# A change to a kernel

A Trainium2 kernel in Tile. Each change is traced through the code before it is run; then its result is given, and at the end why.

## The inputs

From the reference program:

~~~python
D_MODEL = 1024
BATCH = 1
SEQ = 1024
DEPTH = 1
HEAD_DIM = 64
A_GROUPS = 12
A_WIDTH = A_GROUPS * HEAD_DIM
A_CHUNK = 128
B_BLOCKS = 12
B_WIDTH = 768
B_BLOCK_DIM = B_WIDTH // B_BLOCKS
B_CONV = 4
RG_C = 8.0
C_HEADS = 12
C_WIDTH = C_HEADS * HEAD_DIM
C_CONFIGS = ((128, 1), (512, 4), (2048, 16))
ATT_BLOCK = 128
N_BUCKETS = 32
MAX_DISTANCE = 2048
N_BRANCH = 3
D_FF = 2816
FFN_CONV = 3
EPS = 1e-6
NEG_INF = -1e30
IN_COLS = 2 * A_WIDTH + 2 * B_WIDTH + 3 * C_WIDTH + N_BRANCH * D_MODEL
kernel_name = "hybrid_gated_parallel_mixers"
_first_inputs = setup_inputs
~~~

The reference program's inputs, by name, type and shape:

~~~text
x: float32 [1, 1024, 1024]
c: float32 [1, 1024]
w_ada: float32 [1, 1024, 6144]
b_ada: float32 [1, 6144]
norm1: float32 [1, 1024]
w_in: float32 [1, 1024, 8448]
a_ln: float32 [1, 768]
a_ws: float32 [1, 12, 128, 128]
a_bs: float32 [1, 12, 128]
b_conv_w: float32 [1, 4, 768]
b_conv_b: float32 [1, 768]
b_wa: float32 [1, 12, 64, 64]
b_ba: float32 [1, 768]
b_wx: float32 [1, 12, 64, 64]
b_bx: float32 [1, 768]
b_lam: float32 [1, 768]
rel_table: float32 [32, 12]
p_a: float32 [1, 768, 1024]
p_b: float32 [1, 768, 1024]
p_c: float32 [1, 768, 1024]
w_out: float32 [1, 1024, 1024]
norm2: float32 [1, 1024]
f_wgate: float32 [1, 1024, 2816]
f_wup: float32 [1, 1024, 2816]
f_conv_w: float32 [1, 3, 2816]
f_conv_b: float32 [1, 2816]
f_wdown: float32 [1, 2816, 1024]
final_norm: float32 [1024]
~~~

## The kernel

This version passes the check below. Parts that the changes do not touch are left out, as marked.

~~~python
import math
from contextlib import ExitStack
import numpy as np
import concourse.bass as bass
import concourse.tile as tile
from concourse import mybir
from concourse._compat import with_exitstack
from concourse.masks import make_identity
F32 = mybir.dt.float32
F32R = mybir.dt.float32r
BF16 = mybir.dt.bfloat16
AF = mybir.ActivationFunctionType
OP = mybir.AluOpType
PSUM = bass.MemoryType.PSUM
DRAM = bass.MemoryType.DRAM
P = 128
S = 1024
D = 1024
KD = D // P
NT = S // P
HALF = 512
W = 768
KW = W // P
NH = 12
# ... lines 25 to 27 left out
EPS = 1e-6
COL = dict(au=0, av=768, bx=1536, bg=2304, cq=3072, ck=3840, cv=4608, z=5376)
RW = 384
CSPLIT = 4
# ... lines 32 to 41 left out
def shape_constants():
# ... lines 43 to 46 left out
    add = np.zeros((2, RW), np.float32)
    for cfg, (ok, dil) in enumerate(((near, 1), (near | hop, 4))):
        bucket = _t5_bucket(np.maximum(delta, 0) * dil)
        onehot[bucket[ok], cfg, np.arange(RW)[ok]] = 1.0
        add[cfg] = np.where(ok, 0.0, BIG)
    add[1] += np.where(near & hop, -math.log(2.0), 0.0).astype(np.float32)
    return {"k_onehot": onehot, "k_add": np.ascontiguousarray(np.broadcast_to(add[None], (P, 2, RW)))}
def bcast_rows(ap, parts, n):
    return bass.AP(tensor=ap.tensor, offset=ap.offset, ap=[[0, parts], [1, n]])
@with_exitstack
def trunk(ctx: ExitStack, tc: tile.TileContext, I: dict, out: bass.AP, dbg=None):
    nc = tc.nc
    pe, act, dve, pool = nc.tensor, nc.scalar, nc.vector, nc.gpsimd
    for n in ("w_ada", "b_ada", "norm1", "w_in", "a_ln", "a_ws", "a_bs", "b_conv_w", "b_conv_b", "b_wa", "b_ba",
              "b_wx", "b_bx", "b_lam", "p_a", "p_b", "p_c", "w_out", "norm2", "f_wgate", "f_wup", "f_conv_w",
              "f_conv_b", "f_wdown", "x"):
        I[n] = I[n][0]
    x = I["x"]
    const = ctx.enter_context(tc.tile_pool(name="const", bufs=1))
    dram = ctx.enter_context(tc.tile_pool(name="dram", bufs=1, space=DRAM))
    ring = ctx.enter_context(tc.tile_pool(name="ring", bufs=1))
# ... lines 68 to 78 left out
    z_scr = {n: rows_scr(n, KW) for n in ("au", "bx", "bg")}
    qk_scr = {n: [dram.tile(sh, F32, name=f"{n}{h}_scr") for h in range(NH)]
              for n, sh in (("q", [2, 2, HD, S]), ("k", [2, HD, S]))}
    g_scr = rows_scr("g", 3 * KD)
    o_scr = {b: rows_scr(f"o{b}", KW) for b in "abc"}
    x2_scr = rows_scr("x2", NT)
    ff_scr = rows_scr("ff", KF)
    def rstd_of(ms, eps_, pl):
        t = pl.tile([P, 1], F32, name="rstd", tag="rstd", bufs=4)
        pool.tensor_scalar(t, ms, eps_, None, op0=OP.add)
        pool.tensor_tensor(t, t, mhalf[:, :1], op=OP.pow)
        return t
    def split_to(h, l, src, l_eng, h_eng=None):
        if h_eng is dve:
            dve.tensor_copy(h, src)
        else:
            act.activation(h, src, AF.Copy)
        l_eng.tensor_tensor(l, src, h.bitcast(F32), op=OP.subtract)
    def kview(w, c0, n, r0=0, r1=None):
        return w[r0:r1, c0:c0 + n].rearrange("(k p) c -> p k c", p=P)
    def raw_tile(view, shape):
        raw = ring.tile([P] + shape, F32, tag="raw", bufs=4, name="raw")
        nc.sync.dma_start(raw, view)
        return raw
    def ring_split(src, shape, l_eng):
        h = ring.tile([P] + shape, F32R, tag="wh", bufs=8, name="wh")
        l = ring.tile([P] + shape, F32R, tag="wl", bufs=8, name="wl")
        split_to(h, l, src, l_eng)
        return h, l
# ... lines 108 to 154 stand in the diff
            j = 0
            for k in range(4):
                th, tl = tcomb[tn][k]
                for a, b in ((wh, th), (wh, tl), (wl, th)):
# ... lines 159 to 165 stand in the diff
            pass
    def unit_ts(gb, tcomb, views, ot):
        raws = [raw_tile(v, [4, 256]) for v in views]
# ... lines 169 to 176 stand in the diff
                    banks[t2][bk] = gb()
                if outs[t2] is None:
                    outs[t2] = ot()
                for i in range(2):
                    t = 2 * t2 + i
                    sl = slice(t * P, t * P + P)
                    j = 0
                    for k in range(4):
                        th, tl = tcomb[tn][k]
                        wh, wl = wc[k // 2]
                        for a, b in ((th, wh), (th, wl), (tl, wh)):
                            pe.matmul(banks[t2][bk][:, 256 * i:256 * i + 256], a[:, sl], b[:, k % 2, :],
# ... lines 189 to 195 stand in the diff
    def gb1(bk=None):
        return pp.tile([P, HALF], F32, tag="g", bufs=6, name="g")
    def mb1():
# ... lines 199 to 227 stand in the diff
        pool.memset(rows, 0.0)
        r0 = 0
        for n_, ap in parts:
            nc.gpsimd.dma_start(rows[r0:r0 + ap.shape[0]], ap)
            at[n_] = r0
            r0 += ap.shape[0]
        return rows
    def vec(n_):
        return I[n_].rearrange("(k p) -> k p", p=P)
    def taps(n_):
        return I[n_].rearrange("j (k p) -> (j k) p", p=P)
    rows0 = row_block([("b_ada", vec("b_ada")), ("norm1", vec("norm1")), ("norm2", vec("norm2")),
                       ("b_conv_w", taps("b_conv_w")), ("b_conv_b", vec("b_conv_b")), ("b_ba", vec("b_ba")),
                       ("b_bx", vec("b_bx")), ("b_lam", vec("b_lam"))], "rows0")
    rows1 = row_block([("f_conv_w", taps("f_conv_w")), ("f_conv_b", vec("f_conv_b")), ("a_bs", I["a_bs"])], "rows1")
    act.activation(crow, crow, AF.Silu)
    pt = mb1()
    pe.transpose(pt[:, :8], crow, ident[:8, :8])
    cond = const.tile([P, 8], F32, name="cond")
    dve.tensor_copy(cond, pt[:, :8])
    cols = []
    for rows in (rows0, rows1):
        pt = mb1()
        pe.transpose(pt[:, :P], rows, ident)
        col = const.tile([P, P], F32, name=f"cols{len(cols)}")
        dve.tensor_copy(col, pt[:, :P])
        cols.append(col)
# ... lines 255 to 258 left out
    def ada_part(pl, third, q):
        acc = pl.tile([P, 256], F32, tag="adaa", bufs=1, name="adaa")
        col = third * D + 256 * q
        for kh in range(2):
            wt = raw_tile(kview(I["w_ada"], col, 256, 512 * kh, 512 * kh + 512), [4, 256])
            for i in range(4):
                k = 4 * kh + i
                if k == 0:
                    dve.tensor_scalar(acc, wt[:, i], cond[:, k:k + 1], None, op0=OP.mult)
                else:
                    dve.scalar_tensor_tensor(acc, wt[:, i], cond[:, k:k + 1], acc, op0=OP.mult, op1=OP.add)
        return acc
    def ada_cols(pl, dst, third, q):
        acc = ada_part(pl, third, q)
        pt = mb1()
        for j in range(2):
            pe.matmul(pt[:, j:j + 1], acc[:, j * P:(j + 1) * P], ones[:, 0:1], start=True, stop=True)
        dve.tensor_tensor(dst[:, 2 * q:2 * q + 2], pt[:, 0:2], c0("b_ada", 8 * third + 2 * q, 2), op=OP.add)
    def rms(xt, pl, junk):
        ms = pl.tile([P, 1], F32, tag="ms", bufs=4, name="ms")
        act.activation(junk, xt, AF.Square, scale=1.0 / math.sqrt(D), accum_out=ms)
        return rstd_of(ms, EPS, pl)
    mod1 = const.tile([P, 2, 8], F32, name="mod1")
    mod2 = const.tile([P, 2, 8], F32, name="mod2")
    def scale_cols(mod, norm, q):
# ... lines 284 to 301 stand in the diff
        for k in range(1, KD):
            dve.scalar_tensor_tensor(acc, early[third, q, k], cond[:, k:k + 1], acc, op0=OP.mult, op1=OP.add)
        pt = mb1()
# ... lines 305 to 318 stand in the diff
            for i in range(4):
# ... lines 320 to 357 stand in the diff
                    post(m, j + i)
                    continue
                if post:
                    post(m)
                nc.scalar.dma_start(dst[j + i], m.rearrange("p a b -> p (a b)"))
            if between:
                between.pop(0)()
    def func(f, scale=1.0):
        return lambda m: act.activation(m, m, f, scale=scale)
    def project_rows(j):
        cc = [512 * j, 512 * j + 256]
        dsts = [(v_scr, COL["cv"], c, None) if c < W else (av_scr, COL["av"], c - W, AF.Gelu_apprx_tanh) for c in cc]
        views = [kview(I["w_in"], col + c, 256, 512 * kh, 512 * kh + 512)
                 for (_, col, c, _) in dsts for kh in range(2)]
        outs = unit_ts(gb1, tcomb, views, ot2)
        for t2 in range(2):
            for m, (dst, _, c, f) in zip(outs[t2], dsts):
                if f:
                    act.activation(m, m, f)
                for h in range(2):
                    r0 = h * HALF + 2 * t2 * P
                    nc.scalar.dma_start(dst[r0:r0 + 2 * P, c:c + 256].rearrange("(a p) c -> p a c", p=P),
                                        m[:, h].rearrange("p (a c) -> p a c", a=2))
    def bias_tables(pl):
        onehot = pl.tile([NB, 2, RW], F32, name="onehot")
        nc.gpsimd.dma_start(onehot, I["k_onehot"])
        rel = pl.tile([NB, NH], F32, name="rel")
        nc.gpsimd.dma_start(rel, I["rel_table"])
        relx = pl.tile([NB, NH, NB], F32, name="relx")
        dve.tensor_scalar(relx, rel[:, :, None].to_broadcast([NB, NH, NB]), -1.0, None, op0=OP.mult)
        for cfg in range(2):
            addt = pl.tile([P, RW], F32, tag="addt", bufs=2, name="addt")
            nc.gpsimd.dma_start(addt, I["k_add"][:, cfg, :])
            for g in range(3):
# ... lines 392 to 394 left out
                t = pl.tile([P, RW], F32, tag="btab", bufs=2, name="btab")
                dve.tensor_tensor(t, pt[:, :RW], addt, op=OP.add)
                nc.scalar.dma_start(b_scr[cfg * NH + 4 * g:cfg * NH + 4 * g + 4, :]
                                    .rearrange("h (i u) -> (h i) u", u=RW), t)
    def recurrence_consts(rg):
        lam = c0("b_lam", 0, KW)
        sp = rg.tile([P, KW], F32, name="sp")
# ... lines 402 to 405 left out
        dve.tensor_scalar(sp, zz, 0.0, None, op0=OP.max)
        dve.tensor_tensor(zz, zz, lam, op=OP.min)
        act.activation(zz, zz, AF.Exp)
        dve.tensor_scalar(w2, zz, 2.0, None, op0=OP.add)
# ... lines 410 to 412 left out
        dve.tensor_scalar(zz, w2, 2.0 / 19, 2.0 / 17, op0=OP.mult, op1=OP.add)
        for j in range(15, 0, -2):
            dve.tensor_tensor(zz, zz, w2, op=OP.mult)
            dve.tensor_scalar(zz, zz, 2.0 / j, None, op0=OP.add)
        dve.tensor_tensor(zz, zz, w_, op=OP.mult)
        dve.tensor_tensor(sp, sp, zz, op=OP.add)
        spp = rg.tile([P, KW], F32, name="spp")
        spn = rg.tile([P, KW], F32, name="spn")
        dve.tensor_scalar(spp, sp, 8.0, None, op0=OP.mult)
        dve.tensor_scalar(spn, sp, -8.0, None, op0=OP.mult)
        return spp, spn
    def recurrence(rg, ct, spp, spn):
# ... lines 425 to 429 left out
        nc.sync.dma_start(xp[:, 3:], z_scr["bx"][ct])
        bd = rg.tile([P, 2, P], F32, tag="bd", bufs=1, name="bd")
        pool.memset(bd, 0.0)
        for g, wn in enumerate(("b_wa", "b_wx")):
            for b in range(2):
                nc.sync.dma_start(bd[64 * b:64 * b + 64, g, 64 * b:64 * b + 64], I[wn][2 * ct + b])
        xv = rt("xv", "xv")[:, :S]
        dve.tensor_scalar(xv, xp[:, 3:], c0("b_conv_w", 3 * KW + ct), c0("b_conv_b", ct), op0=OP.mult, op1=OP.add)
        for j in range(3):
            dve.scalar_tensor_tensor(xv, xp[:, j:j + S], c0("b_conv_w", j * KW + ct), xv, op0=OP.mult, op1=OP.add)
        rr = rt("rr", "rr")[:, :S]
        ii = rt("ii", "ii")[:, :S]
        for g, (dst, bn) in enumerate(((rr, "b_ba"), (ii, "b_bx"))):
            for h in range(2):
                pt = mb1()
                pe.matmul(pt, bd[:, g, :], xv[:, HALF * h:HALF * h + HALF], start=True, stop=True)
                act.activation(dst[:, HALF * h:HALF * h + HALF], pt, AF.Sigmoid, bias=c0(bn, ct))
        aa = rt("xp", "aa")[:, :S]
        th = rt("th", "th")[:, :S]
        act.activation(aa, rr, AF.Exp, scale=spn[:, ct:ct + 1])
        act.activation(th, rr, AF.Tanh, scale=spp[:, ct:ct + 1])
        dve.tensor_tensor(rr, aa, aa, op=OP.mult)
        dve.scalar_tensor_tensor(th, rr, 1.0, th, op0=OP.add, op1=OP.mult)
# ... lines 453 to 457 left out
        dve.tensor_tensor_scan(hs, aa, xv, 0.0, op0=OP.mult, op1=OP.add)
        gg = rt("rr", "gg")[:, :S]
        nc.sync.dma_start(gg, z_scr["bg"][ct])
        dve.tensor_tensor(gg, gg, hs, op=OP.mult)
        nc.sync.dma_start(o_scr["b"][ct], gg)
    def spatial_gating(sg):
        stats = sg.tile([P, NT, 2], F32, name="stats")
        for t in range(NT):
            row = sg.tile([P, D], F32, tag="vs", bufs=1, name="row")[:, :W]
# ... lines 467 to 472 left out
            rs = rstd_of(mv[:, 1:2], EPS, sg)
            pool.tensor_copy(stats[:, t, 0:1], mv[:, 0:1])
            pool.tensor_copy(stats[:, t, 1:2], rs)
# ... lines 476 to 479 left out
        for ct in range(KW):
            rows = slice(ct * P, ct * P + P)
            wr = sg.tile([P, 2, P], F32, tag="wr", bufs=1, name="wr")
            nc.sync.dma_start(wr, I["a_ws"][2 * ct:2 * ct + 2].rearrange("g t s -> t g s"))
# ... lines 484 to 490 left out
            nc.sync.dma_start(lnb, bcast_rows(I["a_ln"][rows], P, P))
            vs = sg.tile([P, NT, P], F32, tag="vs", bufs=1, name="vs")
            nc.sync.dma_start(vs, av_scr[:, rows].rearrange("(t p) c -> p t c", p=P))
            for t in range(NT):
                dve.tensor_scalar(vs[:, t, :], vs[:, t, :], stats[:, t, 0:1], stats[:, t, 1:2], op0=OP.subtract,
                                  op1=OP.mult)
            dve.tensor_tensor(vs, vs, lnb[:, None, :].to_broadcast([P, NT, P]), op=OP.mult)
            uu = sg.tile([P, S], F32, tag="uu", bufs=1, name="uu")
            nc.sync.dma_start(uu, z_scr["au"][ct])
            sv = sg.tile([P, NT, P], F32, tag="sv", bufs=1, name="sv")
            for i in range(2):
                pt = mb1()
                pe.matmul(pt, wst[:, i, :], vs[:, :, HD * i:HD * i + HD], start=True, stop=True)
                act.activation(sv[:, :, HD * i:HD * i + HD], pt.rearrange("p (n c) -> p n c", c=HD), AF.Identity,
                               bias=c1("a_bs", 2 * ct + i))
            for h in range(2):
                pt = mb1()
                for n in range(4):
                    pe.transpose(pt[:, n * P:(n + 1) * P], sv[:, 4 * h + n, :], ident)
                sl = slice(HALF * h, HALF * h + HALF)
                dve.tensor_tensor(uu[:, sl], uu[:, sl], pt, op=OP.mult)
            nc.sync.dma_start(o_scr["a"][ct], uu)
    g_rows = {2: dram.tile([1, D], F32, name="g1_scr"), 5: dram.tile([1, D], F32, name="g2_scr")}
    def ada_row(pl, third, q, bank):
        row = pl.tile([1, 256], F32, tag="grow", bufs=1, name="grow")
        c = third * D + q * 256
        nc.sync.dma_start(row, I["b_ada"][c:c + 256].rearrange("(o n) -> o n", o=1))
        acc = ada_part(pl, third, q)
        pt = bank()
        pe.matmul(pt[0:1, :256], ones[:, 0:1], acc, start=True, stop=True)
        dve.tensor_tensor(row, row, pt[0:1, :256], op=OP.add)
# ... lines 522 to 528 stand in the diff
        recurrence(rg, 0, spp, spn)
        for j in range(3):
            project_rows(j)
            recurrence(rg, 1 + j, spp, spn)
        project(COL["au"], z_scr["au"], func(AF.Gelu_apprx_tanh))
        recurrence(rg, 4, spp, spn)
        recurrence(rg, 5, spp, spn)
    with tc.tile_pool(name="sg", bufs=1) as sg, tc.tile_pool(name="hl", bufs=1) as hlp:
        def store_heads(name, ix, j, t):
            for i in range(2):
                nc.scalar.dma_start(qk_scr[name][2 * j + i][ix], t[HD * i:HD * i + HD, :])
        def parts(m, scale, eng):
            mf = m.rearrange("p a b -> p (a b)")
            h = hlp.tile([P, S], F32R, tag="hl", bufs=2, name="hl")
            act.activation(h, mf, AF.Copy, scale=scale)
            h = h.bitcast(F32)
            if scale == 1.0:
                eng.tensor_tensor(mf.bitcast(F32R), mf, h, op=OP.subtract)
            else:
                eng.scalar_tensor_tensor(mf.bitcast(F32R), mf, scale, h, op0=OP.mult, op1=OP.subtract)
            return h, mf
        def post_q(m, j):
            for c, src in enumerate(parts(m, -0.125, dve)):
                store_heads("q", (1, c), j, src)
                dst = hlp.tile([P, S], F32, tag="hl", bufs=2, name="hlp")
                act.activation(dst.rearrange("p (t r i) -> p t r i", t=NT, r=4),
                               src.rearrange("p (t i r) -> p t r i", t=NT, r=4), AF.Copy)
                store_heads("q", (0, c), j, dst)
        def post_k(m, j):
            for c, src in enumerate(parts(m, 1.0, pool)):
                store_heads("k", (c,), j, src)
        project(COL["z"], g_scr, func(AF.Sigmoid), j1=4)
        spatial_gating(sg)
        project(COL["cq"], None, post_q)
        project(COL["ck"], None, post_k)
    hd_s = ctx.enter_context(ExitStack())
    hd = hd_s.enter_context(tc.tile_pool(name="hd", bufs=1))
    with tc.tile_pool(name="ad", bufs=1) as ad:
        def late(a):
            third, q = (4, 3, 2)[a // 4], a % 4
            if third == 2:
                ada_row(ad, 2, q, mb1)
            else:
                ada_cols(ad, mod2[:, 4 - third, :], third, q)
        project(COL["z"], g_scr, func(AF.Sigmoid), [lambda a=a: (late(a), late(a + 1)) for a in range(0, 12, 2)], 4, 16)
        for q in range(2):
            scale_cols(mod2, "norm2", q)
    def load_head(h):
        def tl():
            return hd.tile([P, 2, S], F32R, tag="qk", bufs=2, name="qk") if h % 2 == 0 else \
                wk.tile([P, 2, S], F32R, tag="ot", bufs=2, name="qk")
        qq, kk = tl(), tl()
        nc.gpsimd.dma_start(qq, qk_scr["q"][h].rearrange("a c b s -> (c b) a s"))
        for i in range(2):
            nc.gpsimd.dma_start(kk[HD * i:HD * i + HD], qk_scr["k"][h].rearrange("c b s -> b c s"))
        qp, qn, kh, kl = qq[:, 0], qq[:, 1], kk[:, 0], kk[:, 1]
        bt = hd.tile([P, 2, 256], F32, tag="bt", bufs=2, name="bt")
        for cfg in range(2):
            row = b_scr[cfg * NH + h:cfg * NH + h + 1, :]
            for q in range(4):
                if cfg == 0:
                    src = bass.AP(tensor=row.tensor, offset=row.offset + 127 - q, ap=[[RW - 4, 32], [1, 256]])
                else:
                    src = bass.AP(tensor=row.tensor, offset=row.offset + 127 - 32 * q, ap=[[RW - 1, 32], [1, 256]])
                nc.sync.dma_start(bt[32 * q:32 * q + 32, cfg, :], src)
        return qp, qn, kh, kl, bt
    project(COL["z"], g_scr, func(AF.Sigmoid), (), 16, 20)
    head0 = load_head(0)
    project(COL["z"], g_scr, func(AF.Sigmoid), (), 20, 3 * KD)
    x1.close()
    ps1.close()
    ps2 = ctx.enter_context(ExitStack())
    pq = ps2.enter_context(tc.tile_pool(name="ps2", bufs=1, space=PSUM))
    ps2a = ctx.enter_context(ExitStack())
    pqa = ps2a.enter_context(tc.tile_pool(name="ps2a", bufs=1, space=PSUM, side="right"))
    def gbank(name="g"):
        return pq.tile([P, HALF], F32, tag="g", bufs=2, name=name)
    def tbank(name="t"):
        return pq.tile([P, HALF], F32, tag="t", bufs=2, name=name)
    def sbank(name="s"):
        return pqa.tile([P, HALF], F32, tag="s", bufs=2, name=name)
    def obank(name="o"):
        return pqa.tile([P, HALF], F32, tag="o", bufs=2, name=name)
    mp_s = ctx.enter_context(ExitStack())
    mrg = [mp_s.enter_context(tc.tile_pool(name=f"mrg{h}", bufs=1, side="right")) for h in range(2)]
    mp = mp_s.enter_context(tc.tile_pool(name="mp", bufs=1, side="right"))
    merged = [mp.tile([P, S], F32, tag="m", bufs=8, name="m") for _ in range(KD)]
    def oT(h):
        return mrg[h].tile([P, HALF], F32R, tag="oT", bufs=2 * KW, name="oT")
    def load_branch(b, h, ks):
        res = {}
        for k in ks:
            hh, ll = oT(h), oT(h)
            raw = ll.bitcast(F32)
            nc.sync.dma_start(raw, o_scr[b][k][:, HALF * h:HALF * h + HALF])
# ... lines 624 to 626 left out
    MORDER = [(0, 0), (1, 0), (0, 1), (1, 1)] + [(c, h) for c in range(2, 6) for h in range(2)] \
        + [(6, 0), (7, 0), (6, 1), (7, 1)]
    def merge(b, zi, emit, xs, then=None, k0=0, k1=KW, chunk=6):
# ... lines 630 to 632 left out
        def load(co):
            gate = raw_tile(g_scr[zi * KD + co], [S])
# ... lines 635 to 638 left out
        order = [(0, 0), (0, 1), (1, 0), (1, 1)] * (b == "a") + MORDER[4 * (b == "a"):]
        for at_, (co, h) in enumerate(order):
# ... lines 641 to 643 left out
            gate, ws = loaded[co]
# ... lines 645 to 647 left out
            for k in range(n):
                wh, wl = ws[k // g]
                xh, xl = xs[k0 + k, h]
# ... lines 651 to 662 left out
        dve.tensor_tensor(gate, pt, gate, op=OP.mult)
        pool.tensor_tensor(merged[co][:, sl], merged[co][:, sl], gate, op=OP.add)
    def load_values(ap, hp):
        rows = slice(P * hp, P * hp + P)
        v1 = ap.tile([P, NT, P], F32, tag="v1", bufs=2, name="v1")
# ... lines 668 to 674 left out
    def head_steps(ap, h, pairs):
# ... lines 676 to 684 left out
        def logits(s_):
# ... lines 686 to 705 left out
            for cfg, idx, of, n in todo:
                dve.tensor_tensor_reduce(out=pm[:, of:of + n], in0=sb[:, of:of + n], in1=bt[:, cfg, 256 - n:],
                                         scale=1.0, scalar=3e38, op0=OP.add, op1=OP.min,
                                         accum_out=stt[:, cfg, 0, idx:idx + 1])
                act.activation(pm[:, of:of + n], pm[:, of:of + n], AF.Exp, scale=-1.0,
                               bias=stt[:, cfg, 0, idx:idx + 1], accum_out=stt[:, cfg, 1, idx:idx + 1])
# ... lines 712 to 781 left out
        for s_ in range(7):
            yield h + DQ * s_, lambda s_=s_: logits(s_)
        yield h + DQ * 6 + 0.02, factors
        for s_ in range(7):
# ... lines 786 to 799 left out
    with tc.tile_pool(name="att", bufs=1) as ap, tc.manual_schedule(engines={mybir.EngineType.PE}):
        pairs, xlast = {}, {}
        fill = filler()
        steps = [(t, 1, f) for h in range(NH) for t, f in head_steps(ap, h, pairs)]
# ... lines 804 to 806 left out
        for _, _, f in sorted(steps, key=lambda x_: x_[:2]):
            f()
        for _ in fill:
# ... lines 810 to 819 left out
        raw = raw_tile(kview(I["p_c"], 256 * q, 256, CSPLIT * P, W), [KW - CSPLIT, 256])
        pc.append(ring_split(raw, [KW - CSPLIT, 256], (dve, pool)[q % 2]))
    for h in range(2):
        for co in range(KD):
            nc.sync.dma_start(mhl[co][h][1].bitcast(F32), g_scr[2 * KD + co][:, HALF * h:HALF * h + HALF])
    for h in range(2):
        for co in range(KD):
            sl = slice(HALF * h, HALF * h + HALF)
# ... lines 828 to 830 left out
            for k in range(KW - CSPLIT):
                wh, wl = pc[co // 2]
                xh, xl = xlast[CSPLIT + k, h]
                for a_, b_ in ((wh, xh), (wh, xl), (wl, xh)):
# ... lines 835 to 837 left out
            tmp = ring_tmp([HALF])
            dve.tensor_tensor(tmp, pt, ml.bitcast(F32), op=OP.mult)
            dve.tensor_tensor(tmp, merged[co][:, sl], tmp, op=OP.add)
            split_to(mh, ml, tmp, pool)
    mp_s.close()
    xc2p = x2s.enter_context(tc.tile_pool(name="xc2", bufs=1, side="right"))
    xc2 = {n: xc2m for n in mtag}
    xc2.update({n: xc2p for n in ("B11", "B21", "T1")})
    with tc.tile_pool(name="xh", bufs=1, side="right") as xh_:
        gl_s = ctx.enter_context(ExitStack())
        gl = gl_s.enter_context(tc.tile_pool(name="gl", bufs=1))
        g1b = gl.tile([P, D], F32, name="g1b")
        nc.sync.dma_start(g1b, bcast_rows(g_rows[2], P, D))
        tcomb2 = {n: [None] * 4 for n in ("B11", "B21", "B22", "T1", "T2", "T3", "T4")}
        xlow = [None] * KD
        for h in range(2):
            x2 = [gl.tile([P, D], F32, tag="x2", bufs=4, name="x2") for _ in range(4)]
            for i in range(4):
                nc.scalar.dma_start(x2[i], x[(4 * h + i) * P:(4 * h + i + 1) * P, :])
            for c in range(4):
                cs = slice(256 * c, 256 * c + 256)
                ws = []
                for kh in range(2):
                    raw = raw_tile(kview(I["w_out"], 256 * c, 256, 512 * kh, 512 * kh + 512), [4, 256])
                    ws += [ring_split(raw[:, 2 * p:2 * p + 2, :], [2, 256], (dve, pool)[p]) for p in range(2)]
                for i in range(4):
                    pt = gbank("go")
                    j = 0
                    for k in range(KD):
                        wh, wl = ws[k // 2]
                        mh, ml = mhl[k][h]
                        sl = slice(i * P, i * P + P)
                        for a_, b_ in ((mh, wh), (mh, wl), (ml, wh)):
                            pe.matmul(pt[:, :256], a_[:, sl], b_[:, k % 2, :], start=(j == 0), stop=(j == 3 * KD - 1))
                            j += 1
                    tmp = ring_tmp([256])
                    dve.tensor_tensor(tmp, pt[:, :256], g1b[:, cs], op=OP.mult)
                    dve.tensor_tensor(x2[i][:, cs], x2[i][:, cs], tmp, op=OP.add)
            for i in range(4):
                t = 4 * h + i
                nc.scalar.dma_start(x2_scr[t], x2[i])
                rs = rms(x2[i], gl, gl.tile([P, D], BF16, tag="junk", bufs=1, name="junk"))
                dve.tensor_scalar(x2[i], x2[i], rs, None, op0=OP.mult)
            def mod_t(k, dst):
# ... lines 882 to 884 left out
                if k % 2:
                    act.activation(dst, pt, AF.Identity, scale=mod2[:, 0, k:k + 1], bias=mod2[:, 1, k:k + 1])
                else:
                    dve.tensor_scalar(dst, pt, mod2[:, 0, k:k + 1], mod2[:, 1, k:k + 1], op0=OP.mult, op1=OP.add)
            if h == 0:
                for k in range(KD):
                    xlow[k] = xslot(xc2, "B22" if k >= 4 else "T4", F32, "xlow")
                    mod_t(k, xlow[k])
                    block(tcomb2, xc2, "B21" if k >= 4 else "B11", k % 4, xlow[k])
            else:
                b12, b22 = [[xh_.tile([P, HALF], F32, tag="xhi", bufs=8, name="xhi") for _ in range(4)]
                            for _ in range(2)]
                t1 = [xslot(xc2, "T3", F32, "t1") for _ in range(4)]
                t2 = [xslot(xc2, "B22", F32, "t2") for _ in range(4)]
                sub = lambda o_, a_, b_: dve.tensor_tensor(o_, a_, b_, op=OP.subtract)
                for kk in range(4):
                    mod_t(kk, b12[kk])
                    mod_t(kk + 4, b22[kk])
                    sub(t1[kk], b12[kk], xlow[kk])
                    block(tcomb2, xc2, "T1", kk, t1[kk], (dve, pool)[kk % 2])
                    sub(t2[kk], b22[kk], t1[kk])
                for kk in range(4):
                    block(tcomb2, xc2, "T2", kk, t2[kk], (dve, pool)[kk % 2])
                    sub(b12[kk], b22[kk], b12[kk])
                for kk in range(4):
                    block(tcomb2, xc2, "T3", kk, b12[kk], (dve, pool)[kk % 2])
                    sub(t2[kk], t2[kk], xlow[kk + 4])
                for n, src in (("T4", t2), ("B22", b22)):
                    for kk in range(4):
                        block(tcomb2, xc2, n, kk, src[kk], pool)
        gl_s.close()
    ps2.close()
    ps3 = ctx.enter_context(ExitStack())
    p3 = {bk: ps3.enter_context(tc.tile_pool(name=f"ps3{bk}", bufs=1, space=PSUM, side=side))
          for bk, side in (("x", "right"), ("z", "left"))}
    def gb3(bk="z"):
        pl = "x" if bk in "xy" else "z"
        return p3[pl].tile([P, HALF], F32, tag="g", bufs=4, name="g3")
    g2p = ctx.enter_context(tc.tile_pool(name="g2p", bufs=1))
    g2b = g2p.tile([P, D], F32, name="g2b")
    with tc.tile_pool(name="ff", bufs=1) as ff:
        for f0 in range(0, KF, 2):
            gp = [ff.tile([P, S + 2], F32, tag="gp", bufs=3, name="gp") for _ in range(2)]
# ... lines 928 to 936 stand in the diff
                    next(unit)
                    next(unit)
            run(gate)
            ys = []
            for i in range(2):
                y = ff.tile([P, S], F32, tag="y", bufs=2, name="y")
                ft = f0 + i
                dve.tensor_scalar(y, gp[i][:, 2:], c1("f_conv_w", 2 * KF + ft), c1("f_conv_b", ft), op0=OP.mult,
                                  op1=OP.add)
                for j in range(2):
                    dve.scalar_tensor_tensor(y, gp[i][:, j:j + S], c1("f_conv_w", j * KF + ft), y, op0=OP.mult,
                                             op1=OP.add)
                act.activation(y, y, AF.Gelu_apprx_tanh)
                ys.append(y)
            run(upper)
            for i in range(2):
                uf = up[i].rearrange("p a b -> p (a b)")
                dve.tensor_tensor(uf, uf, ys[i], op=OP.mult)
                nc.scalar.dma_start(ff_scr[f0 + i], uf)
            if f0 < 8:
                ada_row(ff, 5, f0 // 2, gb3)
        nc.sync.dma_start(g2b, bcast_rows(g_rows[5], P, D))
    ps3.close()
    p4 = ctx.enter_context(tc.tile_pool(name="ps4", bufs=1, space=PSUM))
    dn = ctx.enter_context(tc.tile_pool(name="dn", bufs=1))
    accs = [dn.tile([P, D], F32, tag="acc", bufs=NT, name="acc") for _ in range(NT)]
    lo, hi = slice(0, HALF), slice(HALF, D)
# ... lines 964 to 966 left out
    def dn_load(f, n):
        fr, wr = [[None, None] for _ in range(n)], [[None, None] for _ in range(n)]
        for half, s_ in enumerate((lo, hi)):
            for i in range(n):
                r = xslot(xc2, ("B11", "B21")[half], F32, "fr")
                nc.sync.dma_start(r, ff_scr[f + i][:, s_])
                fr[i][half] = r
                w = xslot(xc2, ("T1", "T2")[half], F32, "wr")
                nc.sync.dma_start(w, I["f_wdown"][(f + i) * P:(f + i + 1) * P, s_])
                (dve, pool)[i % 2].tensor_tensor(w, w, g2b[:, s_], op=OP.mult)
                wr[i][half] = w
        return fr, wr
    def t_split(src, l_eng):
        h, l = xslot(xc2, "T3", name="th"), xslot(xc2, "T4", name="tl")
        split_to(h, l, src, l_eng)
        return h, l
    def tblocks(fr):
        b = []
        for kk in range(2):
            b.append((fr[kk][0], fr[kk][1], fr[kk + 2][0], fr[kk + 2][1]))
        yield "B11", [t_split(x_[0], pool) for x_ in b]
        yield "B21", [t_split(x_[2], pool) for x_ in b]
        def tmp():
            return xslot(xc2, "B22", F32, "tt")
        t1 = [tmp() for _ in b]
        for t, x_ in zip(t1, b):
            dve.tensor_tensor(t, x_[1], x_[0], op=OP.subtract)
        yield "T1", [t_split(t, pool) for t in t1]
        t2 = [tmp() for _ in b]
        for t, u, x_ in zip(t2, t1, b):
            dve.tensor_tensor(t, x_[3], u, op=OP.subtract)
        yield "T2", [t_split(t, pool) for t in t2]
        yield "B22", [t_split(x_[3], pool) for x_ in b]
        t3 = [tmp() for _ in b]
        for t, x_ in zip(t3, b):
            dve.tensor_tensor(t, x_[3], x_[1], op=OP.subtract)
        yield "T3", [t_split(t, pool) for t in t3]
        t4 = [tmp() for _ in b]
        for t, u, x_ in zip(t4, t2, b):
            dve.tensor_tensor(t, x_[2], u, op=OP.subtract)
        yield "T4n", [t_split(t, pool) for t in t4]
    def wblocks(wr):
        b = []
        for kk in range(2):
            b.append((wr[kk][0], wr[kk + 2][0], wr[kk][1], wr[kk + 2][1]))
        sp = lambda s, e: ring_split(s, [HALF], e)
        yield [sp(x_[0], pool) for x_ in b]
        yield [sp(x_[1], pool) for x_ in b]
        def tmp():
            return ring.tile([P, HALF], F32, tag="raw", bufs=4, name="wt")
        s1 = [tmp() for _ in b]
        for t, x_ in zip(s1, b):
            pool.tensor_tensor(t, x_[2], x_[3], op=OP.add)
        yield [sp(t, dve) for t in s1]
        s2 = [tmp() for _ in b]
        for t, u, x_ in zip(s2, s1, b):
            pool.tensor_tensor(t, u, x_[0], op=OP.subtract)
        yield [sp(t, dve) for t in s2]
        s4 = [tmp() for _ in b]
        for t, u, x_ in zip(s4, s2, b):
            dve.tensor_tensor(t, x_[1], u, op=OP.subtract)
        yield [sp(t, dve) for t in s4]
        s3 = [tmp() for _ in b]
        for t, x_ in zip(s3, b):
            pool.tensor_tensor(t, x_[0], x_[2], op=OP.subtract)
        yield [sp(t, dve) for t in s3]
        yield [sp(x_[3], dve) for x_ in b]
    STEPS = (("x", 0, lo), ("y", 0, lo), ("z", 4, hi), ("x", 4, lo), ("z", 4, lo), ("x", 4, hi), ("x", 0, hi))
    def xb():
        return p4.tile([P, HALF], F32, tag="x", bufs=4, name="xb")
    def zb():
        return p4.tile([P, HALF], F32, tag="z", bufs=4, name="zb")
    CH = KF // 4
    for ch in range(CH):
# ... lines 1041 to 1043 left out
        banks = {}
        for (tn, ts_), ws, (bk, dt, dsl) in zip(tblocks(fr), wblocks(wr), STEPS):
# ... lines 1046 to 1061 left out
    fnb = ring.tile([P, D], F32, tag="raw", bufs=4, name="fnb")
    nc.sync.dma_start(fnb, bcast_rows(I["final_norm"], P, D))
    for t in range(NT):
        for dh, dsl in enumerate((lo, hi)):
# ... lines 1066 to 1068 left out
            for f_, w_ in zip(fs, wl_):
                th, tl = f_[t // 4]
                wh, wl = w_[dh]
# ... lines 1072 to 1077 left out
        rs = rms(accs[t], dn, xc2p.tile([P, D], BF16, tag="T1", bufs=8, name="junk"))
# ... lines 1079 to 1098 left out
~~~

## The check

Each version is built for the chip and then run in the instruction-level simulator with its race detector on. The run must end, and the outputs must be finite and agree with the reference within bounds. A version can fail by a data race, a semaphore race, a deadlock, NaN or inf, wrong values, a read of memory that it has not written, or a refusal by the build. The simulator fills memory that was never written with NaN and refuses most reads of bytes that still belong to an earlier tile. Tile gives a tile its slot at its first write; tiles of one tag take their slots in the order in which the code first writes them, while other ready work may be reordered; a deadlock over slots is found when the kernel is built.

## Change 1, to the kernel above

~~~diff
--- before.py
+++ after.py
@@ -108,47 +108,44 @@
     def ring_tmp(shape):
         return ring.tile([P] + shape, F32, tag="st", bufs=3, name="st")
     def weight_combos(a11, a12, a21, a22, shape, engs=(pool, dve, pool, dve), l_engs=(dve, pool)):
+        src = {"A11": a11, "A12": a12, "A22": a22}
+        formed = {"S1": (a21, OP.add, a22), "S2": ("S1", OP.subtract, a11), "S3": (a11, OP.subtract, a21),
+                  "S4": (a12, OP.subtract, "S2")}
         j = [0]
-        def sp(src):
+        def get(name):
+            if name not in src:
+                x_, op, y_ = formed[name]
+                s_ = src[name] = ring_tmp(shape)
+                engs[int(name[1]) - 1].tensor_tensor(s_, src.get(x_) if isinstance(x_, str) else x_,
+                                                     src.get(y_) if isinstance(y_, str) else y_, op=op)
             j[0] += 1
-            return ring_split(src, shape, l_engs[j[0] % len(l_engs)])
-        yield "A11", sp(a11)
-        yield "A12", sp(a12)
-        s1 = ring_tmp(shape)
-        engs[0].tensor_tensor(s1, a21, a22, op=OP.add)
-        yield "S1", sp(s1)
-        s2 = ring_tmp(shape)
-        engs[1].tensor_tensor(s2, s1, a11, op=OP.subtract)
-        yield "S2", sp(s2)
-        s3 = ring_tmp(shape)
-        engs[2].tensor_tensor(s3, a11, a21, op=OP.subtract)
-        yield "S3", sp(s3)
-        yield "A22", sp(a22)
-        s4 = ring_tmp(shape)
-        engs[3].tensor_tensor(s4, a12, s2, op=OP.subtract)
-        yield "S4", sp(s4)
+            return ring_split(src[name], shape, l_engs[j[0] % len(l_engs)])
+        return get
     ORDER = (("A11", "B11", "x"), ("A12", "B21", "y"), ("S1", "T1", "z"), ("S2", "T2", "x"), ("S3", "T3", "x"),
              ("A22", "T4", "w"), ("S4", "B22", "z"))
-    def unit_evac(step, banks, m0, m1):
-        if step == 0:
+    EARLY_ORDER = (ORDER[0], ORDER[2], ORDER[1]) + ORDER[3:]
+    def unit_evac(wn, banks, m0, m1):
+        if wn == "A11":
             act.activation(m0[0], banks["x"], AF.Copy)
-        elif step == 1:
+        elif wn == "A12":
             dve.tensor_tensor(m0[0], banks["y"], m0[0], op=OP.add)
-        elif step == 3:
+        elif wn == "S2":
             act.activation(m0[1], banks["x"], AF.Copy)
-        elif step == 4:
+        elif wn == "S3":
             act.activation(m1[0], banks["x"], AF.Copy)
             dve.tensor_tensor(m1[1], banks["z"], m1[0], op=OP.add)
-        elif step == 5:
+        elif wn == "A22":
             dve.tensor_tensor(m1[0], m1[0], banks["w"], op=OP.subtract)
-        elif step == 6:
+        elif wn == "S4":
             dve.tensor_tensor(m0[1], banks["z"], m0[1], op=OP.add)
-    def unit_ws(gb, tcomb, v0, v1, m0, m1):
-        r0 = raw_tile(v0, [KD, P])
-        r1 = raw_tile(v1, [KD, P])
+    def unit_raw(v0, v1):
+        return raw_tile(v0, [KD, P]), raw_tile(v1, [KD, P])
+    def unit_ws(gb, tcomb, raws, m0, m1, order=ORDER):
+        r0, r1 = raws
         banks = {}
-        wc = weight_combos(r0[:, :4, :], r0[:, 4:, :], r1[:, :4, :], r1[:, 4:, :], [4, P])
-        for step, ((wn, (wh, wl)), (_, tn, bk)) in enumerate(zip(wc, ORDER)):
+        get = weight_combos(r0[:, :4, :], r0[:, 4:, :], r1[:, :4, :], r1[:, 4:, :], [4, P])
+        for wn, tn, bk in order:
+            wh, wl = get(wn)
             fresh = bk not in banks
             if fresh:
                 banks[bk] = gb(bk)
@@ -159,7 +156,7 @@
                     pe.matmul(banks[bk], a[:, k, :], b, start=(fresh and j == 0), stop=(j == 11),
                               skip_group_check=True)
                     j += 1
-            unit_evac(step, banks, m0, m1)
+            unit_evac(wn, banks, m0, m1)
             yield
     def run(unit):
         for _ in unit:
@@ -169,8 +166,8 @@
         parts = [weight_combos(*[r[:, 2 * p:2 * p + 2, :] for r in raws], [2, 256]) for p in range(2)]
         banks = [{}, {}]
         outs = [None, None]
-        for step, (_, tn, bk) in enumerate(ORDER):
-            wc = [next(g)[1] for g in parts]
+        for wn, tn, bk in ORDER:
+            wc = [g(wn) for g in parts]
             for t2 in range(2):
                 fresh = bk not in banks[t2]
                 if fresh:
@@ -189,7 +186,7 @@
                                       start=(fresh and i == 0 and j == 0), stop=(j == 11), skip_group_check=True)
                             j += 1
                 m0, m1 = outs[t2]
-                unit_evac(step, banks[t2], (m0[:, 0], m0[:, 1]), (m1[:, 0], m1[:, 1]))
+                unit_evac(wn, banks[t2], (m0[:, 0], m0[:, 1]), (m1[:, 0], m1[:, 1]))
         return outs
     ps1 = ctx.enter_context(ExitStack())
     pp = ps1.enter_context(tc.tile_pool(name="ps1", bufs=1, space=PSUM))
@@ -199,29 +196,37 @@
         return pp.tile([P, HALF], F32, tag="m", bufs=2, name="m")
     x1 = ctx.enter_context(ExitStack())
     xc = {n: x1.enter_context(tc.tile_pool(name=f"xc1{n}", bufs=1, side="right"))
-          for n in ("B11", "B21", "T1", "B22", "T4", "T3", "T2")}
+          for n in ("B11", "B21", "T1", "B22", "T4", "T3")}
+    wk_s = ctx.enter_context(ExitStack())
+    wk = wk_s.enter_context(tc.tile_pool(name="wk", bufs=1))
+    def ot2():
+        t = wk.tile([P, 2, 2, HALF], F32, tag="ot", bufs=2, name="ot")
+        return t[:, 0], t[:, 1]
     def xslot(pl, tag, dt=F32R, name="xs"):
         return (pl[tag] if isinstance(pl, dict) else pl).tile([P, HALF], dt, tag=tag, bufs=8, name=name)
     st = ctx.enter_context(ExitStack())
     init = st.enter_context(tc.tile_pool(name="init", bufs=1))
     crow = init.tile([8, P], F32, name="crow")
     nc.scalar.dma_start(crow, I["c"].rearrange("o (k p) -> (o k) p", p=P))
+    xh_s = ctx.enter_context(ExitStack())
+    xh = xh_s.enter_context(tc.tile_pool(name="xh", bufs=1, side="right"))
     early = {}
-    xr = {}
-    for q, third, tag in ((0, 1, "T2"), (0, 0, "T3"), (1, 1, "B22"), (1, 0, "T1")):
-        if tag == "B22":
-            xr = {(k, 0): xslot(xc, "T4", F32, "xr") for k in range(KD)}
-        if True:
+    def load_early(q):
+        for third, tag in ((1, "T3"), (0, "B22")):
             for k in range(KD):
                 w = xslot(xc, tag, F32, "adaw")
                 c = third * D + q * HALF
                 nc.sync.dma_start(w, I["w_ada"][k * P:(k + 1) * P, c:c + HALF])
                 early[third, q, k] = w
+    load_early(0)
     xts = []
     for t in range(NT):
-        xt = init.tile([P, D], F32, tag="xt", bufs=8, name="xt")
+        xt = (init if t < 4 else xh).tile([P, D], F32, tag="xt", bufs=4, name="xt")
         nc.sync.dma_start(xt, x[t * P:(t + 1) * P, :])
         xts.append(xt)
+    first = [unit_raw(kview(I["w_in"], COL["bx"] + j * P, P), kview(I["w_in"], COL["bx"] + (j + 1) * P, P))
+             for j in (0, 2)]
+    load_early(1)
     at = {}
     def row_block(parts, name):
         rows = init.tile([P, P], F32, name=name)
@@ -284,18 +289,14 @@
         sl = slice(4 * q, 4 * q + 4)
         dve.scalar_tensor_tensor(mod[:, 0, sl], mod[:, 0, sl], 1.0, c0(norm, 4 * q, 4), op0=OP.add, op1=OP.mult)
     tcomb = {n: [None] * 4 for n in ("B11", "B21", "B22", "T1", "T2", "T3", "T4")}
-    def block(tco, pl, name, kk, src, l_eng=pool, h_eng=None):
-        h, l = xslot(pl, name), xslot(pl, name)
+    def block(tco, pl, name, kk, src, l_eng=pool, h_eng=None, pair=False):
+        if pair:
+            hl = pl[name].tile([P, 2, HALF], F32R, tag=name, bufs=4, name="xs")
+            h, l = hl[:, 0], hl[:, 1]
+        else:
+            h, l = xslot(pl, name), xslot(pl, name)
         split_to(h, l, src, l_eng, h_eng)
         tco[name][kk] = (h, l)
-    def token_combos(tco, pl, kk, b11, b12, b21, b22, steps=("T1", "T2", "T3", "T4"), eng=None):
-        e = eng or dve
-        t1, t2, t3, t4 = [ring_tmp([HALF]) for _ in range(4)]
-        e.tensor_tensor(t1, b12, b11, op=OP.subtract)
-        e.tensor_tensor(t2, b22, t1, op=OP.subtract)
-        e.tensor_tensor(t3, b22, b12, op=OP.subtract)
-        e.tensor_tensor(t4, t2, b21, op=OP.subtract)
-        return dict(T1=t1, T2=t2, T3=t3, T4=t4)
     def early_cols(dst, third, q):
         acc = ring_tmp([HALF])
         dve.tensor_scalar(acc, early[third, q, 0], cond[:, 0:1], None, op0=OP.mult)
@@ -305,14 +306,24 @@
         for j in range(4):
             pe.matmul(pt[:, j:j + 1], acc[:, j * P:(j + 1) * P], ones[:, 0:1], start=True, stop=True)
         dve.tensor_tensor(dst[:, 4 * q:4 * q + 4], pt[:, 0:4], c0("b_ada", 8 * third + 4 * q, 4), op=OP.add)
-    for q in range(2):
+    def early_mod(q):
         early_cols(mod1[:, 0, :], 1, q)
         early_cols(mod1[:, 1, :], 0, q)
         scale_cols(mod1, "norm1", q)
+    def modulate(eng, dst, src, k):
+        if eng is act:
+            act.activation(dst, src, AF.Identity, scale=mod1[:, 0, k:k + 1], bias=mod1[:, 1, k:k + 1])
+        else:
+            eng.tensor_scalar(dst, src, mod1[:, 0, k:k + 1], mod1[:, 1, k:k + 1], op0=OP.mult, op1=OP.add)
+    early_mod(0)
+    xr = {}
+    for k in range(0, KD, 2):
+        pair = xc["T4"].tile([P, 2, HALF], F32, tag="T4", bufs=4, name="xr")
+        xr[k, 0], xr[k + 1, 0] = pair[:, 0], pair[:, 1]
     for h in range(2):
         for i in range(4):
             t = 4 * h + i
-            rs = rms(xts[t], init, init.tile([P, D], BF16, tag="junk", bufs=2, name="junk"))
+            rs = rms(xts[t], init, init.tile([P, D], BF16, tag="junk", bufs=1, name="junk"))
             dve.tensor_scalar(xts[t], xts[t], rs, None, op0=OP.mult)
         for k in range(KD):
             pt = gb1()
@@ -320,38 +331,66 @@
                 pe.transpose(pt[:, i * P:(i + 1) * P], xts[4 * h + i][:, k * P:(k + 1) * P], ident)
             if h:
                 if k % 2 == 0:
-                    pair = init.tile([P, 2, HALF], F32, tag="xt", bufs=8, name="xr1")
+                    pair = init.tile([P, 2, HALF], F32, tag="xt", bufs=4, name="xr1")
                 xr[k, h] = pair[:, k % 2]
-            if k % 2 and h:
-                act.activation(xr[k, h], pt, AF.Identity, scale=mod1[:, 0, k:k + 1], bias=mod1[:, 1, k:k + 1])
+            if k >= 4:
+                act.activation(xr[k, h], pt, AF.Copy)
+                continue
+            modulate(act if k % 2 else dve, xr[k, h], pt, k)
+            if h == 0:
+                block(tcomb, xc, "B11", k, xr[k, 0], (dve, pool)[k % 2])
             else:
-                dve.tensor_scalar(xr[k, h], pt, mod1[:, 0, k:k + 1], mod1[:, 1, k:k + 1], op0=OP.mult, op1=OP.add)
-            if h == 0:
-                block(tcomb, xc, "B21" if k >= 4 else "B11", k % 4, xr[k, 0], (dve, pool)[k % 2])
+                t1 = ring_tmp([HALF])
+                dve.tensor_tensor(t1, xr[k, 1], xr[k, 0], op=OP.subtract)
+                block(tcomb, xc, "T1", k, t1, (dve, pool)[k % 2])
+    xh_s.close()
+    xc["T2"] = x1.enter_context(tc.tile_pool(name="xc1T2", bufs=1, side="right"))
+    ms_ = [ot2(), ot2()]
+    units = [unit_ws(gb1, tcomb, r, (m0[:, 0], m0[:, 1]), (m1[:, 0], m1[:, 1]), EARLY_ORDER)
+             for r, (m0, m1) in zip(first, ms_)]
+    for _ in range(2):
+        for u in units:
+            next(u)
+    early_mod(1)
+    b11, b12 = [[xr[k, h] for k in range(4)] for h in range(2)]
+    b21, b22 = [[xr[k, h] for k in range(4, KD)] for h in range(2)]
     for kk in range(4):
-        b11, b12, b21, b22 = xr[kk, 0], xr[kk, 1], xr[kk + 4, 0], xr[kk + 4, 1]
-        t1 = ring_tmp([HALF])
-        dve.tensor_tensor(t1, b12, b11, op=OP.subtract)
-        block(tcomb, xc, "T1", kk, t1, (pool, dve)[kk % 2])
-        block(tcomb, xc, "B22", kk, b22, pool)
-        dve.tensor_tensor(b12, b22, b12, op=OP.subtract)
-        dve.tensor_tensor(b22, b12, b11, op=OP.add)
-        block(tcomb, xc, "T2", kk, b22, dve)
-        t4 = ring_tmp([HALF])
-        dve.tensor_tensor(t4, b22, b21, op=OP.subtract)
-        block(tcomb, xc, "T3", kk, b12, dve, dve)
-        block(tcomb, xc, "T4", kk, t4, pool)
+        modulate(dve, b21[kk], b21[kk], kk + 4)
+        block(tcomb, xc, "B21", kk, b21[kk], (pool, dve)[kk % 2])
+    for u in units:
+        next(u)
+    for kk in range(4):
+        modulate(act if kk % 2 else dve, b22[kk], b22[kk], kk + 4)
+        dve.tensor_tensor(b12[kk], b22[kk], b12[kk], op=OP.subtract)
+        t2 = ring_tmp([HALF])
+        dve.tensor_tensor(t2, b12[kk], b11[kk], op=OP.add)
+        block(tcomb, xc, "T2", kk, t2, (pool, dve)[kk % 2])
+        t4 = init.tile([P, HALF], F32, name="t4") if kk == 3 else b21[kk]
+        dve.tensor_tensor(t4, t2, b21[kk], op=OP.subtract)
+        b21[kk] = t4
+    for u in units:
+        next(u)
+    for kk in range(4):
+        block(tcomb, xc, "T3", kk, b12[kk], (pool, dve)[kk % 2])
+    for u in units:
+        next(u)
+    for kk in range(4):
+        block(tcomb, xc, "T4", kk, b21[kk], (pool, dve)[kk % 2], pair=True)
+    for u in units:
+        next(u)
+    for kk in range(4):
+        block(tcomb, xc, "B22", kk, b22[kk], (pool, dve)[kk % 2])
+    for u in units:
+        run(u)
     st.close()
-    wk_s = ctx.enter_context(ExitStack())
-    wk = wk_s.enter_context(tc.tile_pool(name="wk", bufs=1))
-    def ot2():
-        t = wk.tile([P, 2, 2, HALF], F32, tag="ot", bufs=2, name="ot")
-        return t[:, 0], t[:, 1]
+    for j, mm in enumerate(ms_):
+        for i, m in enumerate(mm):
+            nc.scalar.dma_start(z_scr["bx"][2 * j + i], m.rearrange("p a b -> p (a b)"))
     def project(col, dst, post, between=(), j0=0, j1=KW):
         between = list(between)
         for j in range(j0, j1, 2):
             m0, m1 = ot2()
-            run(unit_ws(gb1, tcomb, kview(I["w_in"], col + j * P, P), kview(I["w_in"], col + (j + 1) * P, P),
+            run(unit_ws(gb1, tcomb, unit_raw(kview(I["w_in"], col + j * P, P), kview(I["w_in"], col + (j + 1) * P, P)),
                         (m0[:, 0], m0[:, 1]), (m1[:, 0], m1[:, 1])))
             for i, m in enumerate((m0, m1)):
                 if dst is None:
@@ -522,7 +561,7 @@
         nc.sync.dma_start(g_rows[third][:, q * 256:q * 256 + 256], row)
     with tc.tile_pool(name="bt", bufs=1) as btp:
         bias_tables(btp)
-        project(COL["bx"], z_scr["bx"], None)
+        project(COL["bx"], z_scr["bx"], None, (), 4)
     project(COL["bg"], z_scr["bg"], func(AF.Gelu_apprx_tanh))
     with tc.tile_pool(name="rg", bufs=1) as rg:
         spp, spn = recurrence_consts(rg)
@@ -928,9 +967,9 @@
             for g in gp:
                 pool.memset(g[:, :2], 0.0)
             up = [ff.tile([P, 2, HALF], F32, tag="up", bufs=3, name="up") for _ in range(2)]
-            gate = unit_ws(gb3, tcomb2, kview(I["f_wgate"], f0 * P, P), kview(I["f_wgate"], (f0 + 1) * P, P),
+            gate = unit_ws(gb3, tcomb2, unit_raw(kview(I["f_wgate"], f0 * P, P), kview(I["f_wgate"], (f0 + 1) * P, P)),
                            *[(g[:, 2:2 + HALF], g[:, 2 + HALF:]) for g in gp])
-            upper = unit_ws(gb3, tcomb2, kview(I["f_wup"], f0 * P, P), kview(I["f_wup"], (f0 + 1) * P, P),
+            upper = unit_ws(gb3, tcomb2, unit_raw(kview(I["f_wup"], f0 * P, P), kview(I["f_wup"], (f0 + 1) * P, P)),
                             *[(u[:, 0], u[:, 1]) for u in up])
             if f0 == 0:
                 for unit in (gate, upper):
~~~

### Trace

1. Hunks in order.
- `weight_combos` changes from a generator to a closure `get(name)`. It touches `st` (3 slots), `wh`/`wl` (8 each) and `raw` (4).
- `unit_evac` is keyed by weight name. `EARLY_ORDER` puts S1 before A12. `unit_ws` takes ready raws, and `unit_ts` calls `g(wn)`.
- The pools `wk` (left) and `xh` (right) open before the norm phase, and the `xc` pool T2 opens after `xh` closes.
- `early` moves to tags T3 and B22 in two batches. `xt` is split between `init` and `xh`, 4 slots each. Four raws are prefetched.
- `block` gains `pair`, and `token_combos` goes.
- `early_mod`, `modulate`, the paired T4 slots and the interleaved pair of units are new. T1 is formed in the transpose loop, and `bx` tiles 0 to 3 are stored directly.
- `project("bx")` starts at 4. The FFN calls wrap their views in `unit_raw`.

2. `get` algebra. S1 is `a21 + a22` on `engs[0]`; S2 is `src["S1"] - a11` on `engs[1]`; S3 is `a11 - a21` on `engs[2]`; S4 is `a12 - src["S2"]` on `engs[3]`. These match the removed lines, engine for engine. Could `src.get("S1")` be None? Both orders visit S1 before S2 and S2 before S4, so no. `j[0]` rises before the split, so A11 takes `l_engs[1]` as before.

3. Evacuation under `EARLY_ORDER` (x, z, y, x, x, w, z). A11 copies x to m0[0]. S1 has no branch. A12 adds y to m0[0]. S2 copies x (A11B11+S2T2) to m0[1]. S3 copies x to m1[0], then m1[1] = z + m1[0], with z holding S1T1 only. A22 subtracts w. S4 adds z to m0[1]. Each bank still has one `start`, at its fresh step. In these units each bank's first matmul clears the bits and the rest leave them; moving S1 ahead of A12 swaps two different banks and changes neither group.

4. PSUM slots for two interleaved units. Tag `g` has 6. First writes: x0, x1, z0, z1, y0, y1 make six, then w0 and w1. Does w0 wait for ever? y0 is last read by the A12 evacuation, which comes three steps earlier and needs nothing later. The 16 transpose banks before are freed by their modulate or Copy. `early_mod(1)` runs between steps but uses `mb1`, tag `m`. Closed.

5. `st` slots. `early_cols` and `t1` rotate before the units. After the second `next`, S1 of unit 0 and S1 of unit 1 hold two slots. `early_mod(1)` takes two `acc` tiles in turn through the third; each frees after its four matmuls. `t2` for kk=0..3 rotates through that slot, freed by `block` and by `dve.tensor_tensor(t4, t2, b21[kk]...)`. Then S2 of unit 0 takes it and, reading S1, frees that slot for S2 of unit 1. With S2 twice held, S3 rotates in the one left and S4 ends the hold. No cycle.

6. `raw` slots. `first` writes four 4 KiB raws and holds all four up to step S4. Does anything ask for a fifth meanwhile? `early_cols` reads `early` tiles, `load_early` uses `xslot`, and `ada_part` is not called here. The next request is `project` after the units. Closed.

7. `early` tiles. `load_early(0)` fills T3 (third 1) and B22 (third 0), 8 each. `load_early(1)` needs the same 16 slots, which `early_mod(0)` frees. Its DMAs wait on the sync queue, so does `early_mod(0)` need a later sync DMA? `crow` comes by `nc.scalar`, `rows0` by `nc.gpsimd`, and xt and raws were queued earlier. Batch 1 is consumed by `early_mod(1)`, before the first T3 and B22 blocks are written.

8. Modulation. `early_mod(0)` fills columns 0 to 3 of `mod1`; the loop modulates only k<4 and copies k>=4 raw through `act.activation(xr[k, h], pt, AF.Copy)`. After `early_mod(1)` columns 4 to 7 exist, and b21 and b22 are modulated in place, once each. T1 = xr[k,1]-xr[k,0] is formed before `b12[kk]` is overwritten. Then b12 becomes b22-b12 (T3), t2 = that + b11, t4 = t2-b21. All agree with the old formulas. B21 is split before b21 is overwritten with t4.

9. Paired T4 slots. Four 4 KiB slots hold xr(0,1), (2,3), (4,5), (6,7) of h=0. T4 block kk=0 needs (0,1), last read by the t2 ops of kk=0 and 1. kk=1 needs (2,3), freed by t2 of kk=3. kk=2 needs (4,5), which holds b21[0] and b21[1], read by blocks 0 and 1. kk=3 needs (6,7): b21[2] is read by block 2, but b21[3] would be its own source, a self-wait. `t4 = init.tile(...) if kk == 3` moves that source away, and xr[7,0] is last read by that subtract. The cycle is avoided.

10. `xt` slots. In `init`, xts[0..3] take 4; the h=1 pairs for k=0,2,4,6 need them freed, and h=0 has transposed all four rows by then. xts[4..7] sit in `xh`, last read by h=1 transposes, before `xh_s.close()`. T2 then reuses that space, and its first write follows those reads.

11. Operand order per unit step. Two `next` calls need B11 and T1, both filled for k=0..3 inside the loop. B21 precedes A12, T2 precedes S2, T3 precedes S3, T4 precedes A22, B22 precedes the final `run`. No `tcomb` entry is None when read. The slots of B11, T1, B21 and T2 are each written by exactly 8 tiles.

12. Space, per partition. Left, old: xt 8x4096 + junk 2x2048 = 36864 bytes. New: xt 16384 + junk 2048 + t4 2048 + wk 2x8192 = 36864. Right, old: 7x16384 = 114688; new: 6x16384 + 4x4096 = 114688, and the same after T2 replaces `xh`. The sums are equal. Stack order holds: `init` above `wk` on the left, `xh` above the six `xc` pools on the right.

13. Output of the early units. Columns start at j = 0 and 2, the stores go to `z_scr["bx"][2 * j + i]` for 0..3, and `project(..., (), 4)` does 4 and 5. Its `ot2()` tile waits for an early `ot` tile's release, after both stores of that tile. `z_scr` is written on every index before `recurrence` reads it.

14. FFN. Raws for gate and upper are now written at call time: exactly 4. `run(gate)` needs no further raw, and `ada_row` takes two after gate and upper have run. No cycle.

15. Operand legality. GpSimd gets only SBUF operands: in the changed lines `split_to` sources are `st`, xr and raw tiles and the `t4` tile of `init`. PSUM is read by `act` or `dve`. `h.bitcast(F32)` on `hl[:, 0]` is a bitcast of an AP, as `mf.bitcast(F32R)` does. The pool name "xh" occurs twice, at disjoint times; whether names must differ is not shown.

16. Weighing. No fault was found. The riskiest access is the T4 pair write over live xr pairs, closed by the separate `init` tile for kk == 3; next is the `st` hold of two S1 tiles, closed by the third rotating slot. The forecast is a pass, with residual risk in omitted lines and the repeated pool name.

Verdict before the run: it passes the check (chance of passing: 87 in 100).

### Result

The version passed the check.

## Why change 1 passed

A near version deadlocked:

~~~text
DeadlockException: Deadlock detected!
Tile xs_876 (needed by I-877, InstActivation from kernel.py::95) is waiting for a slot of tag 'T4' of pool 'xc1T4' (bufs=4); all of that tag's slots are held by xr_373, xs_867, xs_870, xs_873.
Tile raw_1439 (needed by I-1440, InstDMACopy from kernel.py::101) is waiting for a slot of tag 'raw' (without tag= or offset=, a tile's tag is its name) of pool 'ring' (bufs=4); all of that tag's slots are held by raw_1159, raw_1161, raw_1299, raw_1301.
[cut]
~~~

From that version to this one:

~~~diff
--- before.py
+++ after.py
@@ -366,5 +366,7 @@
         dve.tensor_tensor(t2, b12[kk], b11[kk], op=OP.add)
         block(tcomb, xc, "T2", kk, t2, (pool, dve)[kk % 2])
-        dve.tensor_tensor(b21[kk], t2, b21[kk], op=OP.subtract)
+        t4 = init.tile([P, HALF], F32, name="t4") if kk == 3 else b21[kk]
+        dve.tensor_tensor(t4, t2, b21[kk], op=OP.subtract)
+        b21[kk] = t4
     for u in units:
         next(u)
~~~

The place most likely to break is the T4 tag of `xc["T4"]`. Its four 4 KiB slots hold `xr[0..7, 0]` in pairs, and `block(..., "T4", ..., pair=True)` asks for four more pair tiles. Blocks 0 and 1 take the pairs (0,1) and (2,3), whose last reads are the `t2` additions. Block 2 takes pair (4,5), whose contents `b21[0]` and `b21[1]` blocks 0 and 1 have split. Block 3 needs pair (6,7). In the near version `b21[3]` was still in that pair, and block 3's own `split_to` had to read it: the new tile waited for a slot that only its own reader could release.

The message shows this. `xs_876`, first written by an activation, waits on T4 while `xr_373` and `xs_867`, `xs_870`, `xs_873` hold it: three finished blocks and one surviving `xr` pair. The wait of `raw_1439` is likely a follow-on: its holders have higher numbers than `xs_876`, so they belong to later units, whose work sits behind the T4 stop.

`t4 = init.tile([P, HALF], F32, name="t4") if kk == 3 else b21[kk]` moves the source out, so the subtraction is the last read of `xr[7, 0]` and the pair is free once block 2 has read `b21[2]`. The rule, that a tile waits for a slot until every access to its holder is done, comes from the message and the code. A build deadlock gives no program, so nothing reaches a chip.

The trace in hindsight. Step 9 decided the case: it walked the four pair slots, found the self-wait at kk == 3 and the line that removes it, and the near version's message confirms this. Step 6 is false where it says "holds all four up to step S4": the two `r1` raws (a21, a22) are last read by the A22 split, and only the two `r0` raws, which hold a12, last until S4. Its finding of no fifth request in that stretch stands. The byte sums of step 12 recount to 36864 and 114688 before and after. The result settles the doubt in step 15 about the pool name "xh" used twice at disjoint times, as well as the `st` and bank rotations of steps 4 and 5.

To carry over. When new tiles are to take slots whose old tiles still feed them, walk the slots in order of first write and check that each new tile's source does not sit in the slot it must take; with paired slots, check both halves of the last pair.
